# A change to a kernel

A Trainium2 kernel in raw Bass. Each change is traced through the code before it is run; then its result is given, and at the end why.

## The inputs

From the reference program:

~~~python
D_MODEL = 1024
BATCH = 1
SEQ = 512
DEPTH = 2
CTX_LEN = 256
GRID_W = 64
N_EVEN = (DEPTH + 1) // 2
N_ODD = DEPTH // 2
N_MOD = 9
D_FF = 2816
NORM_EPS = 1e-6
NEG_INF = -1e30
ROPE_BASE = 10000.0
NA_HEADS = 8
NA_HD = 64
NA_WIN_H = 8
NA_WIN_W = 16
NA_QB_W = 16
NA_KB_W = NA_QB_W + NA_WIN_W
NA_PROJ = 3 * NA_HEADS * NA_HD
DN_HEADS = 4
DN_DK = 128
DN_DV = 128
DN_CONV = 5
DN_CHUNK = 64
DN_QKV = DN_HEADS * (2 * DN_DK + DN_DV)
DN_PROJ = DN_QKV + DN_HEADS * DN_DV + 4 * DN_HEADS
EVEN_PROJ = NA_PROJ + DN_PROJ
EVEN_MIX_W = NA_HEADS * NA_HD + DN_HEADS * DN_DV
SWA_HEADS = 16
SWA_KV_HEADS = 4
SWA_HD = 64
SWA_WINDOW = 128
SWA_BLOCK = 128
ODD_PROJ = (SWA_HEADS + 2 * SWA_KV_HEADS) * SWA_HD
ODD_MIX_W = SWA_HEADS * SWA_HD
kernel_name = "hybrid_na_deltanet_swa_prefix_dit"
_drawn_inputs = setup_inputs
def setup_inputs(seed: int = 0) -> dict:
    key = jax.random.key(seed)
    ks = jax.random.split(key, 20)
    f32 = jnp.float32
    def nrm(k, shape, fan_in, gain=1.0):
        return jax.random.normal(k, shape, f32) * (gain * fan_in ** -0.5)
    dt = jnp.exp(jax.random.uniform(ks[14], (N_EVEN, 2, DN_HEADS), f32, math.log(1e-3), math.log(1e-1)))
    return {
        "x": jax.random.normal(ks[0], (BATCH, SEQ, D_MODEL), f32),
        "c": jax.random.normal(ks[1], (BATCH, D_MODEL), f32),
        "ctx": jax.random.normal(ks[2], (BATCH, CTX_LEN, D_MODEL), f32),
        "c_ctx": jax.random.normal(ks[3], (D_MODEL,), f32),
        "ada_w": nrm(ks[4], (DEPTH, D_MODEL, N_MOD * D_MODEL), D_MODEL, 0.5),
        "ada_b": 0.02 * jax.random.normal(ks[5], (DEPTH, N_MOD * D_MODEL), f32),
        "norm_g": 1.0 + 0.02 * jax.random.normal(ks[6], (DEPTH, 3, D_MODEL), f32),
        "ffn_w_up": nrm(ks[7], (DEPTH, 2, D_MODEL, 2 * D_FF), D_MODEL),
        "ffn_w_down": nrm(ks[8], (DEPTH, 2, D_FF, D_MODEL), D_FF),
        "even_w_in": nrm(ks[9], (N_EVEN, D_MODEL, EVEN_PROJ), D_MODEL),
        "even_w_out": nrm(ks[10], (N_EVEN, EVEN_MIX_W, D_MODEL), EVEN_MIX_W),
        "na_rpb": 0.1 * jax.random.normal(ks[11], (N_EVEN, NA_HEADS, 2 * NA_WIN_H - 1, 2 * NA_WIN_W - 1), f32),
        "dn_conv_w": nrm(ks[12], (N_EVEN, DN_CONV, DN_QKV), DN_CONV),
        "dn_a_log": jnp.log(jax.random.uniform(ks[13], (N_EVEN, 2, DN_HEADS), f32, 1.0, 16.0)),
        "dn_dt_bias": dt + jnp.log(-jnp.expm1(-dt)),
        "dn_norm_w": 1.0 + 0.02 * jax.random.normal(ks[15], (N_EVEN, DN_DV), f32),
        "odd_w_in": nrm(ks[16], (N_ODD, D_MODEL, ODD_PROJ), D_MODEL),
        "odd_w_out": nrm(ks[17], (N_ODD, ODD_MIX_W, D_MODEL), ODD_MIX_W),
        "swa_sink": jax.random.normal(ks[18], (N_ODD, SWA_HEADS), f32),
        "final_norm_g": 1.0 + 0.02 * jax.random.normal(ks[19], (D_MODEL,), f32),
    }
def setup_inputs(seed=0):
    import zlib
    import numpy as np
    out = dict(_drawn_inputs(seed))
    spreads = {}
    factors = {'norm_g': 7.243,
     'na_rpb': 23.609,
     'dn_norm_w': 8.0,
     'swa_sink': 8.0,
     'final_norm_g': 8.127}
    for name, (base, spread) in spreads.items():
        noise = np.random.default_rng([zlib.crc32(name.encode()), seed]).standard_normal(out[name].shape)
        drawn = base * np.exp(spread * noise) if base else spread * noise
        out[name] = __import__('jax').numpy.asarray(drawn.astype(out[name].dtype))
    for name, factor in factors.items():
        out[name] = (out[name] * factor).astype(out[name].dtype)
    return out
~~~

## The kernel

This version passes the check below. Parts that the changes do not touch are left out, as marked.

~~~python
import numpy as np
import concourse.bass as bass
from concourse import mybir
from contextlib import ExitStack
D = 1024
T_LAT, T_CTX = 512, 256
T = T_LAT + T_CTX
P = 128
KD = D // P
DEPTH = 2
N_MOD = 9
# ... lines 12 to 21 stand in the diff
HD = 64
GRID_W, ROWS = 64, T_LAT // 64
# ... lines 24 to 26 left out
RAW_SLOTS, SPLIT_SLOTS = 4, 3
ADA_BUFS = 3
ADA_FIRST = KD
ADA_LAG = 4
RAW_LEAD = 2
FUSED = 3
POOL_OUT = 2
NEG = -1e30
PROBS = 4
V_TILES = 9
PAIR = ("P1", "P2", "P3", "P4", "P5", "P6", "P7")
PAIR_QUARTER = {"P1": "A11", "P7": "A11", "P2": "A12", "P3": "A12", "P5": "A21", "P4": "A22"}
SUMS = {"P7": 1, "P6": 2, "P5": 3, "P3": 4}
LATE_NORMS = (0, 1, 2, 3, 4, 5)
TU = T + 2
U_CTX, SHIFT, U_LAT = 0, T_CTX, T_CTX + 2
WIDE, NARROW = TU // 2 + 1, TU // 2 - 1
AT = 512 - NARROW
# ... lines 45 to 60 stand in the diff
        items += [("down", layer, f, part, i) for i in (range(KD) if part else FIRST_DOWNS)]
    return items
def insert_before(items, match, extra):
    at = next(i for i, x in enumerate(items) if x[:len(match)] == match)
    return items[:at] + extra + items[at:]
def ada_chunks(layer, terms):
    return [(layer, t, j) for t in terms for j in range(KD)]
def ada_plan(items):
    plan = {}
    def over(chosen, chunks):
        for c, chunk in enumerate(chunks):
            for v in range(2):
# ... lines 73 to 92 stand in the diff
    s = [("start",)] + late(0, ffn_products(0, 0), FUSED)
    if mixers:
# ... lines 95 to 109 left out
    items = []
# ... lines 111 to 125 left out
def even_products():
# ... lines 127 to 152 left out
    units = attention_products(list(range(24)))
# ... lines 154 to 168 left out
RESIDUAL = ("down", "out")
QUARTERS = {"A11": ("gate", 0, "P7"), "A12": ("gate", 1, "P3"), "A21": ("up", 0, "P5"), "A22": ("up", 1, "P4")}
def weight_slots(items):
    out = []
    for x in items:
        if x[0] in ("gate", "up", "out", "proj"):
            out.append((x, KD, 16 if x[2] == "ab" else P))
# ... lines 176 to 182 stand in the diff
    freed, tenants, counts, places = [-1] * 2 * RAW_SLOTS, [None] * 2 * RAW_SLOTS, [0] * 2 * RAW_SLOTS, []
    for n, (x, k, w) in enumerate(slots):
# ... lines 185 to 195 left out
def weight_units(items, slots):
    sizes = {x: k * w for x, k, w in slots}
    units, last_in, at = [], {}, 0
# ... lines 199 to 209 left out
def build(nc, a, out, items):
# ... lines 211 to 213 left out
    slot_of = {x: n for n, (x, _, _) in enumerate(slots)}
    raw_place = raw_places(items, slots)
    units = weight_units(items, slots)
# ... lines 217 to 222 stand in the diff
    plan = ada_plan(items)
    ada_order = ada_chunks(0, [0]) + [c for i in sorted(plan) for c, v in plan[i] if not v]
    ada_no = {c: n for n, c in enumerate(ada_order)}
    term_no = {c[:2]: n for n, c in enumerate([c for c in ada_order[ADA_FIRST:] if c[2] == KD - 1])}
    on_dve = lambda n: 2 * max(n - 1, 0)
    norm_no = {x: i for i, x in enumerate([x for x in items if x[0] == "norm"])}
    glu_no = {x[1:]: i for i, x in enumerate([x for x in items if x[0] in ("up", "P3")])}
# ... lines 230 to 250 left out
    norm_of = lambda x: 3 * x[1] + 2 * x[2] if x[0] in ("gate", "up", "down") + PAIR else 3 * x[1] + 1
# ... lines 252 to 257 left out
    with ExitStack() as ctx:
# ... lines 259 to 264 left out
        wh = [sb(f"wh{i}", [P, KD * P], f32r) for i in range(SPLIT_SLOTS)]
        wl = [sb(f"wl{i}", [P, KD * P], f32r) for i in range(SPLIT_SLOTS)]
# ... lines 267 to 281 left out
        stats = sb("stats", [P, 2 * TU])
        sumsq, std = stats[:, 0:T], stats[:, T:2 * T]
        rstd = sb("rstd", [P, TU])
# ... lines 285 to 291 left out
        uh = ub("uh", [P, KD, TU], f32r)
        ul = ub("ul", [P, KD, TU], f32r)
# ... lines 294 to 351 left out
        uv = [[t[:, TU * i:TU * i + TU] for i in range(2)] for t in (stats, held)]
# ... lines 353 to 389 left out
        ada_summed = sem("ada_summed")
        ada_biased = sem("ada_biased")
        hi_split, lo_split = sem("hi_split"), sem("lo_split")
        product_done = sem("product_done")
# ... lines 394 to 397 left out
        pair_lo, summed, held_copied, quarter_added, t_added, t_high, t_low = (sem(n) for n in
# ... lines 399 to 413 left out
        masks_loaded, table_made, nv_loaded, nqk_loaded, m8_loaded, rope_loaded = (sem(n) for n in
# ... lines 415 to 437 left out
        def released(x):
# ... lines 439 to 468 left out
            return [({"norm": std_ready, "l2": l2_std,
                      "cum": cum_read, "dnA": lmat_done, "dnN": n_ready, "dnY": y_ready, "dnX": x_ready, "dnV": kd_ready,
# ... lines 471 to 476 stand in the diff
            if x[0] == "norm":
# ... lines 478 to 484 stand in the diff
        def late_bank(u):
# ... lines 486 to 521 left out
        tenants, before = {}, {}
# ... lines 523 to 548 left out
        def x_before(*match):
            at = next(i for i, x in enumerate(items) if x[:len(match)] == match)
# ... lines 551 to 601 left out
        def t_tiles(x, j):
            high, low = a_of(x)
            first, second = (width_of(cols) for cols in halves(x))
# ... lines 605 to 614 left out
        def ffn_no(x):
            return 2 * x[1] + x[2]
        def weight_tile(x, ring):
            _, n, h, _ = units[unit_of[x]]
            return ring[h // 2][:, QUARTER * (h % 2):QUARTER * (h % 2) + n]
        def pair_weight(x):
            if x[0] == "P6":
                return s2
            return raw_of(PAIR_QUARTER[x[0]], x)
        def raw_of(quarter, x):
            return raw_tile(slot_of[(quarter,) + x[1:]])
        def raw_tile(n):
            _, k, w = slots[n]
            b = raw_place[n][0]
            return raw[b // 2][:, QUARTER * (b % 2):QUARTER * (b % 2) + k * w]
        def unit_ahead(x):
            return 4 if x[0] in PAIR or x[0] == "down" else 2
        def issued(u, i):
            x, _, _, free_at = units[u]
            return number[x] <= i + unit_ahead(x) and free_at <= i
# ... lines 635 to 669 left out
        def score_parts(u, a_):
            at = first_score(u, a_)
# ... lines 672 to 720 left out
        def mod_terms(x, *terms):
            layer, s = x[1] // 3, x[1] % 3
            return max(term_no[layer, 3 * s + t] for t in terms) + 1
        def l2_after(x):
            if not l2_items:
                return None
            at = number[x]
            ahead = [j for j, y in enumerate(l2_items) if number[y] == at + 4]
            return ahead[0] if ahead else None
# ... lines 730 to 741 stand in the diff
                    T_LOWS.update({at("up", 1): 0, at("up", 2): 1, at("up", 3): 2, downs[0]: 3})
        silu_first_at, low_at = {}, {}
        for key in pair_no:
            i = number[("P3",) + key]
            low_at[items[i + 2] if items[i + 1][0] == "P6" else items[i + 1]] = ("P3",) + key
            i = number[("P5",) + key]
            silu_first_at[items[i - 1] if items[i - 1][0] == "P1" else items[i]] = ("P3",) + key
# ... lines 749 to 770 left out
        def _(sp):
            weights_asked = [0]
            def load_raw(last):
                for n in range(weights_asked[0], min(last + 1, len(slots))):
                    b, _, freed_by = raw_place[n]
                    for m in freed_by:
                        sp.wait_ge(*raw_freed(m))
                    src = a["w"][slot_at[n]:slot_at[n + 1]].rearrange("(p c) -> p c", p=P)
                    sp.dma_start(raw_tile(n), src).then_inc(raw_loaded[b], 16)
# ... lines 780 to 783 left out
            def load_ada_start(k):
                sp.dma_start(ada_start[k][:, :], a["ada_w"][ada_order[k]] if k else a["shift_w"]).then_inc(start_loaded[k], 16)
# ... lines 786 to 795 left out
            for dst, src in ((mean_w, "mean_w"), (ones_w, "ones_w"), (dn_w, "dn_w")):
                sp.dma_start(dst[:, :], a[src]).then_inc(const_loaded, 16)
            sp.dma_start(rows[:, :], a["rows"].to_broadcast([P, 40])).then_inc(const_loaded, 16)
# ... lines 799 to 804 stand in the diff
                sp.dma_start(bias_hbm[o, hd, r], toeplitz[:, hd, ROWS - 1 - r:2 * ROWS - 1 - r, 16 - 8 * o:48 - 8 * o]) \
                    .then_inc(table_made, 16)
# ... lines 807 to 831 left out
            asked = [ADA_FIRST]
            last_even = max((slot_of[x] for x in proj_order), default=0)
            def load_ada(last):
                upto = ADA_FIRST + sum(not v for i in plan if i <= last for _, v in plan[i])
                for n in range(asked[0], upto):
                    sp.wait_ge(ada_summed, on_dve(max(ADA_FIRST, n - ADA_BUFS + 1)))
# ... lines 838 to 843 stand in the diff
                    load_raw(min(slot_of[x] + lead, last_even) if lead else slot_of[x])
                if x[0] == "P1":
                    load_raw(slot_of[("A22",) + x[1:]])
                if x[0] in ("gate", "up", "P1", "P2") and x[1:3] == (0, 0) and "dnA" in no:
                    second = x[0] in ("up", "P2")
                    if x[5] == 2 and not second:
                        sp.wait_ge(rpb_scaled, 1)
                        sp.dma_start(rpb8.rearrange("h r c -> (h r) c"), rpb_s[0:120, :]).then_inc(rpb_loaded, 16)
# ... lines 852 to 863 stand in the diff
                    sp.dma_start(couple[:, :, :], a["couple"]).then_inc(masks_loaded, 16)
                if x == ("dnT", 0, 0):
                    sp.wait_ge(product_done, number[("proj", 0, "nv", 3)] + 1)
                    for half in (4, 5):
                        sp.wait_ge(raw_loaded[half], 16 * max((m for b, m, _ in raw_place[:last_even + 1] if b == half), default=0))
# ... lines 869 to 884 left out
                if x == ("dnO", LAST - 1, 1):
                    sp.wait_ge(product_done, number[("dnK", LAST - 1, 1)] + 1)
# ... lines 887 to 889 left out
                if x == ("dnV", LAST, 1):
                    sp.wait_ge(product_done, number[x] + 1)
                    for cols in (slice(0, P), slice(3 * P, 4 * P)):
                        load_nv(cols)
                if x == ("dnK", LAST, 1):
                    sp.wait_ge(product_done, number[x] + 1)
# ... lines 896 to 900 left out
                if x[0] == "proj" and x[1] == 0:
                    k = proj_order.index(x) - 12
                    if k == 0:
                        sp.wait_ge(table_made, 16 * 16 + 16 * 3 * ROWS * NA_HEADS)
                        sp.wait_ge(ada_summed, on_dve(ADA_FIRST + sum(not v for i, c in plan.items() if i < number[x] for _, v in c)))
# ... lines 906 to 916 left out
                if x[0] == "S" and 1 <= x[1] < 14:
                    sp.wait_ge(max_done, 2 * x[1])
                    load_bias(x[1] + 2)
                if x == ("proj", 1, "k", 0):
# ... lines 921 to 927 stand in the diff
                if i < POOL_OUT:
                    sp.wait_ge(out_ready_pool, POOL_OUT + i + 1)
# ... lines 930 to 934 left out
        def _(pool):
            nc.gpsimd.memset(eps[:, :], EPS).then_inc(constants_set, 1)
            nc.gpsimd.memset(rstd[:, SHIFT:SHIFT + 2], 1.0).then_inc(constants_set, 1)
            done = [FUSED]
# ... lines 939 to 945 stand in the diff
                                                weight_tile(x, wh).bitcast(f32), ALU.subtract).then_inc(lo_split, 1)
                    done[0] += 1
            def norm_heads(u):
                pool.wait_ge(inv_done, u + 1)
                for a_, normed in ((0, p0_normed), (1, p1_normed)):
                    nc.gpsimd.tensor_scalar(prob(u, a_), prob(u, a_), srec[:, u, a_:a_ + 1], 1.0, ALU.mult, ALU.mult).then_inc(normed, 1)
            for x in items:
                split_up_to(number[x])
                if x == ("spread",):
# ... lines 955 to 960 left out
                    for k in range(POOL_OUT):
                        nc.gpsimd.tensor_tensor(y_out[k], fin[k][:, :], fin[2][:, :], ALU.mult).then_inc(out_ready_pool, 1)
# ... lines 963 to 966 left out
                if x[0] == "dnA":
# ... lines 968 to 971 left out
                    nc.gpsimd.tensor_tensor(below_tile(x[1], d), decay_tile(x[1], d), over_heads(STRICT[d]), ALU.mult).then_inc(em_ready, 1)
# ... lines 973 to 1017 left out
        def _(act):
            done = [0]
            def split_unit():
                x, n, _, free_at = units[done[0]]
                if x[0] in SUMS:
                    act.wait_ge(summed, 4 * pair_no[x[1:]] + SUMS[x[0]])
                    src = pair_weight(x)
                else:
                    at = slot_of[(PAIR_QUARTER[x[0]],) + x[1:] if x[0] in PAIR else x]
                    b, m, _ = raw_place[at]
                    act.wait_ge(raw_loaded[b], 16 * m)
                    src = raw_tile(at)
# ... lines 1030 to 1036 left out
            def hold_product(x):
                if x[0] == "P1":
                    act.wait_ge(t_low, KD * ffn_no(x) + KD)
                q, cols = pair_no[x[1:]], columns_of(x)
                act.wait_ge(product_done, number[x] + 1)
# ... lines 1042 to 1044 left out
                else:
                    kept = {"P1": t1, "P6": u2, "P5": u4}[x[0]][:, 0:width_of(cols)]
                    if q:
                        act.wait_ge(quarter_added, 3 * q - 3 + {"P1": 1, "P5": 2, "P6": 3}[x[0]])
# ... lines 1049 to 1054 left out
            def silu_second(x):
                act.wait_ge(product_done, number[x] + 1)
# ... lines 1057 to 1059 left out
            def glu_high(x):
                act.wait_ge(glu_done, glu_no[x[1:]] + 1)
                high = a_of(x)[0]
                if lat_only(x):
                    nc.scalar.activation(high[:, x[4], 0:T_LAT], pieces(x, af)[0][1], ACT.Copy).then_inc(a_hi, 1)
# ... lines 1065 to 1078 stand in the diff
                ins.then_inc(t_high, 1)
            def square(m, i):
# ... lines 1081 to 1100 left out
            def o_roots(first, last):
                act.wait_ge(o_summed, last)
# ... lines 1103 to 1110 left out
            def y_high(x):
                u = x[1]
                act.wait_ge(product_done, number[x] + 1)
                dst, src = y_target(uh if u < 24 else ah, u), y_source(group_bank(x), u)
# ... lines 1115 to 1134 left out
            def finish_product(x):
# ... lines 1136 to 1138 left out
                parts = pieces(x)
# ... lines 1140 to 1189 left out
                else:
# ... lines 1191 to 1193 left out
                    if x[2] == "k":
                        _, t, b = parts[0]
                        nc.scalar.activation(sw_k[:, x[3], T_LAT:T], t, ACT.Identity, bias=b)
                    _, t, b = parts[-1]
# ... lines 1198 to 1213 left out
            for k in range(KD):
# ... lines 1215 to 1228 left out
                shift_high(0, k, uh).then_inc(shift_hi, 1)
                square(0, k)
            for x in items:
# ... lines 1232 to 1238 left out
                    hold_product(x)
                elif x[0] == "P3":
# ... lines 1241 to 1247 stand in the diff
                    last = segs_of(x)[-1][1]
                    act.wait_ge(product_done, i + 1)
# ... lines 1250 to 1383 left out
        def _(dve):
# ... lines 1385 to 1469 left out
            def gated_second(x):
                dve.wait_ge(silu_done, silu_no[("second",) + x[1:]] + 1)
                gated_half(x, 1).then_inc(glu_done, 1)
            def quarter_sum(x):
                q = pair_no[x[1:]]
                a11, a12, a21, a22 = (pair_weight((m,) + x[1:]) for m in ("P1", "P2", "P5", "P4"))
                if x[0] == "P6":
                    dve.wait_ge(summed, 4 * q + 1)
                    dve.wait_ge(t_low, KD * ffn_no(x) + KD)
                    if q:
                        dve.wait_ge(pair_lo, pair_low_no[x] - len(PAIR) + 1)
                    nc.vector.tensor_tensor(s2, a22, a11, ALU.subtract).then_inc(summed, 1)
                elif x[0] == "P7":
                    for kind in QUARTERS:
                        b, m, _ = raw_place[slot_of[(kind,) + x[1:]]]
                        dve.wait_ge(raw_loaded[b], 16 * m)
                    dve.wait_ge(pair_lo, pair_low_no[("P1",) + x[1:]] + 1)
                    if q:
                        dve.wait_ge(summed, 4 * q)
                    nc.vector.tensor_tensor(a11, a11, a21, ALU.subtract).then_inc(summed, 1)
                elif x[0] == "P5":
                    dve.wait_ge(summed, 4 * q + 2)
                    nc.vector.tensor_tensor(a21, a21, a22, ALU.add).then_inc(summed, 1)
                else:
# ... lines 1494 to 1513 stand in the diff
                (ua, ub), (va, vb) = ([t[:, cols] for cols in halves(x)] for t in uv[j % 2])
                for high, low, src in zip(*t_tiles(x, j), (ub, ua, va)):
                    ins = nc.vector.tensor_tensor(low, src, high.bitcast(f32), ALU.subtract)
                ins.then_inc(t_low, 1)
            def t_make(x, s):
                m = norm_of(x)
                if m:
                    dve.wait_ge(mod_ready, mod_terms(("norm", m), 0, 1))
# ... lines 1522 to 1527 stand in the diff
                        cols = u_cols(lo, hi)
                        nc.vector.scalar_tensor_tensor(out=t[:, cols], in0=h[:, k, lo:hi], scalar=term[:, scale, k, v:v + 1],
                                                       in1=rstd[:, cols], op0=ALU.mult, op1=ALU.mult)
# ... lines 1531 to 1537 stand in the diff
                nc.vector.tensor_tensor(vb, vb, ub, ALU.subtract).then_inc(t_added, 1)
                dve.wait_ge(t_added, n + 1)
                nc.vector.tensor_tensor(ub, ub, near, ALU.subtract).then_inc(t_added, 1)
                dve.wait_ge(t_added, n + 2)
                nc.vector.tensor_tensor(near, near, vb, ALU.add).then_inc(t_added, 1)
                dve.wait_ge(t_added, n + 3)
# ... lines 1544 to 1550 stand in the diff
                dve.wait_ge(t_high, KD * ffn_no(x) + HALF_K + j + 1)
                for t, k in zip(uv[j % 2], (j, HALF_K + j)):
                    ins = nc.vector.tensor_tensor(low[:, k, cols], t[:, cols], high[:, k, cols].bitcast(f32), ALU.subtract)
                ins.then_inc(t_low, 1)
            def finish_product(x):
                scale_product(x)
                parts = pieces(x)
# ... lines 1558 to 1563 left out
            def conv_taps(c):
# ... lines 1565 to 1567 left out
                for n, j in enumerate((0, 1, 3, 4)):
# ... lines 1569 to 1571 left out
                    for (lo, hi), t, _ in pieces(proj_order[c]):
                        first, last = lo - min(sh, 0), hi - max(sh, 0)
# ... lines 1574 to 1577 left out
            def gates():
                dve.wait_ge(gate_chain, 5)
                nc.vector.scalar_tensor_tensor(out=decay[:, :, :], in0=ab[:, :, 0:8], scalar=0.0, in1=sp_a[:, :, :],
                                               op0=ALU.max, op1=ALU.add).then_inc(gate_chain, 1)
# ... lines 1582 to 1674 left out
            def ada_half(c, v):
                layer, t, j = c
# ... lines 1677 to 1688 left out
            def y_lows(u):
                dve.wait_ge(y_hi, group_of(u) + 1)
                high, low = (uh, ul) if u < 24 else (ah, al)
                dst, src, hi = y_target(low, u), y_source(group_bank(("O", u)), u), y_target(high, u)
# ... lines 1693 to 1708 left out
            def ada_term(layer, t):
                m = term_no[layer, t]
                spread_out = lambda v: v.unsqueeze(2).to_broadcast([P, KD, 2])
# ... lines 1712 to 1748 left out
            for x in items:
# ... lines 1750 to 1753 left out
                if x[0] == "P6":
                    gate_first(x)
                elif x[0] == "P4":
# ... lines 1757 to 1763 stand in the diff
                        u_lows(x, down_at(x) - 2)
                    if down_at(x) < HALF_K:
                        t_make(x, HALF_K + down_at(x))
                        t3_sum(x, down_at(x))
                if x[0] == "norm":
                    m = norm_no[x]
                    dve.wait_ge(std_ready, m + 1)
                    if x == final:
                        nc.vector.reciprocal(rstd[:, 0:T_LAT // P], std[:, 0:T_LAT // P]).then_inc(rstd_ready, 1)
# ... lines 1773 to 1781 left out
                elif x[0] == "spread":
                    dve.wait_ge(product_done, i + 1)
                    dve.wait_ge(lo_split, len(low_no))
                    for k in range(POOL_OUT, KD):
                        nc.vector.scalar_tensor_tensor(out=y_out[k], in0=h[:, k, 0:T_LAT], scalar=norm_g[:, 3 * DEPTH, k:k + 1],
                                                       in1=banks_of(x)[:, 0:T_LAT], op0=ALU.mult, op1=ALU.mult).then_inc(out_ready, 1)
# ... lines 1788 to 1927 left out
                elif x[0] in RESIDUAL:
                    k = x[-1]
                    last = x == residuals[-1]
# ... lines 1931 to 1957 left out
                if x == ("S", 1):
                    o_inverses(1, DNY_EARLY, STEPS)
# ... lines 1960 to 1966 stand in the diff
                        ada_term(*c[:2])
        @block.tensor
        def _(pe):
            def dense_step(x, k, xh, xl):
                n, pair = slot_of[x], banks_of(x)
# ... lines 1972 to 1978 left out
            def pair_dense(x):
                bank, fresh = bank_cols(x, columns_of(x)), x[0] in ("P1", "P2", "P7")
                high, low = weight_tile(x, wh), weight_tile(x, wl)
                pe.wait_ge(pair_lo, pair_low_no[x] + 1)
                if x[0] == "P1":
                    pe.wait_ge(t_low, KD * ffn_no(x) + KD)
# ... lines 1985 to 1991 left out
            def dense(x, xh, xl, ready=None):
                pe.wait_ge(lo_split, low_no[x] + 1)
# ... lines 1994 to 1998 left out
            def open_down(y):
                for z in before[y]:
                    for signal in released(z):
                        pe.wait_ge(*signal)
# ... lines 2003 to 2009 stand in the diff
                    dense_step(x, k, *a_of(x))
                for y in others:
                    open_down(y)
                    for k in range(begun(y)):
# ... lines 2014 to 2024 stand in the diff
                    pe.wait_ge(c_ready, 1)
                if k >= 2:
# ... lines 2027 to 2035 left out
            for x in items:
# ... lines 2037 to 2041 left out
                if x == ("start",):
# ... lines 2043 to 2049 left out
                    for k in range(KD):
                        pe.wait_ge(late_lo, k + 1)
                        pe.wait_ge(shift_lo, k + 1)
                        for y in fused:
                            if k == 0:
                                pe.wait_ge(lo_split, low_no[y] + 1)
# ... lines 2056 to 2097 left out
                elif x in slot_of:
# ... lines 2099 to 2105 left out
                        pe.wait_ge(y_lo, 6 if x[1] == 0 else 22)
                        pe.wait_ge(dny_lo, STEPS)
# ... lines 2108 to 2114 stand in the diff
                    src = a_of(x) if x[0] == "down" else u_of(x)
                    dense(x, *src, ready=ready).then_inc(product_done, 1)
# ... lines 2117 to 2255 left out
                elif x[0] == "S":
# ... lines 2257 to 2261 left out
                    for part, parts in enumerate(zip(score_parts(u, 0), score_parts(u, 1))):
# ... lines 2263 to 2265 left out
                        for a_ in range(2):
                            at, k = parts[a_]
                            ins = nc.tensor.matmul(psum[:, at:at + k.shape[1]], attention(u, a_)[0], k, start=True, stop=True)
                    ins.then_inc(product_done, 1)
                elif x[0] == "PT":
                    u, n = x[1], width(x[1]) // P
                    for a_, normed_by in ((0, p0_normed), (1, p1_normed)):
                        pe.wait_ge(normed_by, u + 1)
                        for c in range(n):
                            j = n * a_ + c
                            if wide(u) and u % 2 and j in (0, 4) and ("S", u + 2) in number:
                                pe.wait_ge(max_done, 2 * (u + 2) + 1 + j // 4)
# ... lines 2278 to 2295 left out
def weight_of(x, n, inputs):
    if x[0] in ("gate", "up") or x[0] in QUARTERS:
        kind, half = QUARTERS.get(x[0], (x[0], None))[:2]
        w = inputs["ffn_w_up"][x[1], x[2]]
# ... lines 2300 to 2307 stand in the diff
    return [(2 * (t // per) + a) * per + t % per for a in range(2)]
def mixer_weight(x, inputs):
    if x[0] == "proj" and x[1] == 0:
        w, i = inputs["even_w_in"][0], x[3]
        first = {"nq": 0, "nk": 512, "nv": 1024, "dq": NA_PROJ, "dk": NA_PROJ + 512, "dv": NA_PROJ + 1024,
                 "z": NA_PROJ + DN_QKV, "ab": NA_PROJ + DN_QKV + DN_HEADS * P}[x[2]]
# ... lines 2314 to 2318 left out
        first = SWA_HEADS * HD + (0 if x[2] == "k" else SWA_KV * HD)
# ... lines 2320 to 2325 left out
def constants():
# ... lines 2327 to 2336 left out
    for jb in (0, 1, 3):
# ... lines 2338 to 2341 left out
        m8.append(np.tile(np.where(ok, 0.0, NEG * HD ** 0.5), (ROWS, ROWS)))
# ... lines 2343 to 2356 left out
def layouts(inputs, items):
# ... lines 2358 to 2360 left out
    parts = [feature_major(weight_of(y, n, inputs)).reshape(-1) for n, (y, _, _) in enumerate(weight_slots(items))]
# ... lines 2362 to 2378 left out
def kernel(**inputs):
    import concourse.bacc as bacc
    from concourse.bass_utils import run_bass_kernel_spmd
    inputs = {k: np.asarray(v) for k, v in inputs.items()}
    items = schedule()
# ... lines 2384 to 2391 left out
~~~

## The check

Each version is built for the chip and then run in the instruction-level simulator with its race detector on. The run must end, and the outputs must be finite and agree with the reference within bounds. A version can fail by a data race, a semaphore race, a deadlock, NaN or inf, wrong values, a read of memory that it has not written, or a refusal by the build. The simulator fills memory that was never written with NaN and refuses most reads of bytes that still belong to an earlier tile.

## Change 1, to the kernel above

~~~diff
--- before.py
+++ after.py
@@ -12,10 +12,9 @@
 D_FF = 2816
 FFC = D_FF // P
 PARTS = [4, 2, 4, 4, 4, 4]
-CLASSIC = 4
+FIRST_PARTS = [4, 4, 2, 4, 4, 4]
 HALF_K = KD // 2
 QUARTER = HALF_K * P
-T_STEPS = 7 * HALF_K
 EPS = 1e-6
 LAT, CTX = (0, T_LAT), (T_LAT, T)
 NA_HEADS, DN_HEADS, SWA_HEADS, SWA_KV = 8, 4, 16, 4
@@ -45,16 +44,23 @@
 FIRST_DOWNS = (0, 4, 1, 5, 2, 6, 3, 7)
 def segments(layer, f):
     return [LAT] if (layer, f) == (DEPTH - 1, 1) else [LAT, CTX]
+def parts_of(x):
+    return FIRST_PARTS if x[1:3] == (0, 0) else PARTS
+def classic_part(x):
+    return 1 if x[1:3] == (0, 0) else 0
+def classic_pairs(x):
+    return sum(parts_of(x)[:classic_part(x) + 1])
 def ffn_products(layer, f):
     items = []
-    chunks = [(layer, f, part, c, sum(PARTS[:part]) + c) for part, n in enumerate(PARTS) for c in range(n)]
-    for part, n in enumerate(PARTS):
+    parts, classic = (of(("", layer, f)) for of in (parts_of, classic_pairs))
+    chunks = [(layer, f, part, c, sum(parts[:part]) + c) for part, n in enumerate(parts) for c in range(n)]
+    for part, n in enumerate(parts):
         for key in [x for x in chunks if x[2] == part]:
             j = key[-1]
-            if j < CLASSIC:
+            if j < classic:
                 items += [("gate",) + key, ("up",) + key]
                 continue
-            if j == CLASSIC:
+            if j == classic:
                 items += [("P1",) + key, ("P2",) + key]
             after = [(kind,) + chunks[j + 1] for kind in ("P1", "P2")] if j + 1 < FFC else []
             items += [("P6",) + key, ("P7",) + key] + after[:1] + [("P5",) + key] + after[1:] + [("P4",) + key, ("P3",) + key]
@@ -73,20 +79,26 @@
                 plan.setdefault(chosen[len(chosen) * (2 * c + v) // (2 * len(chunks))], []).append((chunk, v))
     def shares(x):
         if x[0] == "down":
-            return 2 if x[3] + 1 < len(PARTS) else 0
+            full = x[3] + 1 < len(PARTS) and parts_of(x)[x[3]] == HALF_K
+            return 2 if full and x[3] != classic_part(x) else 0
+        if x[3] <= classic_part(x):
+            return 1 if x[3] else 0
         return {"P7": 1, "P5": 1}.get(x[0], 0)
-    kinds = ("gate", "up", "down") + PAIR
+    def within(layer, f):
+        return [i for i, x in enumerate(items) if x[0] in ("gate", "up", "down") + PAIR and x[1:3] == (layer, f)]
     def ahead_of_downs(layer, f):
-        at = [i for i, x in enumerate(items) if x[0] in kinds and x[1:3] == (layer, f)]
+        at = within(layer, f)
         return at[:next(k for k, i in enumerate(at) if items[i][0] == "down")]
-    def later_parts(layer, f):
-        at = [i for i, x in enumerate(items) if x[0] in kinds and x[1:3] == (layer, f) and x[3]]
-        return [i for i in at for _ in range(shares(items[i]))]
+    def spread_out(layer, f):
+        return [i for i in within(layer, f) for _ in range(shares(items[i]))]
+    def outs(layer):
+        return [i for i, x in enumerate(items) if x[:2] == ("out", layer)]
     over(ahead_of_downs(0, 0)[FUSED:], ada_chunks(0, [2]))
-    over(later_parts(0, 0), ada_chunks(0, range(3, 8)))
-    over(ahead_of_downs(0, 1), ada_chunks(0, [8]))
-    over(later_parts(0, 1), ada_chunks(1, range(4)))
-    over(later_parts(1, 0), ada_chunks(1, range(4, N_MOD)))
+    over(spread_out(0, 0), ada_chunks(0, range(3, 8)))
+    over(outs(0), ada_chunks(0, [8]))
+    over(spread_out(0, 1), ada_chunks(1, range(4)))
+    over(spread_out(1, 0), ada_chunks(1, range(4, 8)))
+    over(outs(1), ada_chunks(1, [8]))
     return plan
 def schedule(mixers=True):
     late = lambda m, products, n=1: products[:n] + [("norm", m)] + products[n:]
@@ -176,7 +188,7 @@
         elif x[0] == "P1":
             out += [((a,) + x[1:], HALF_K, P) for a in QUARTERS]
         elif x[0] == "down":
-            out.append((x, PARTS[x[3]], P))
+            out.append((x, parts_of(x)[x[3]], P))
     return out
 def raw_places(items, slots):
     number = {x: i for i, x in enumerate(items)}
@@ -217,6 +229,7 @@
     unit_of = {x: u for u, (x, _, _, _) in enumerate(units)}
     low_no = {x: n for n, x in enumerate([x for x, _, _, _ in units if x[0] not in PAIR])}
     pair_low_no = {x: n for n, x in enumerate([x for x, _, _, _ in units if x[0] in PAIR])}
+    vector_lows = [x for x, _, _, _ in units[FUSED:] if x[0] in ("gate", "up", "down") + PAIR or (x[0] == "out" and x[2] >= 2)]
     pair_no = {x[1:]: n for n, x in enumerate([x for x in items if x[0] == "P1"])}
     slot_at = np.concatenate([[0], np.cumsum([P * k * w for _, k, w in slots])]).tolist()
     number = {x: i for i, x in enumerate(items)}
@@ -471,6 +484,15 @@
                       "dnU": vn_ready, "dnO": o_ready, "dny": dny_read, "vt": v_read, "rope": rope_done, "abt": ab_read}[kind], n)]
         def down_at(x):
             return x[4] if x[3] else FIRST_DOWNS.index(x[4])
+        def makes(x):
+            return 2 if norm_of(x) == 0 else 1
+        def t_start(x):
+            ffns = sorted({y[1:3] for y in items if y[0] == "P1"})
+            return sum((5 + 2 * makes(("",) + f)) * HALF_K for f in ffns if f < x[1:3])
+        def t_made(x, j):
+            return t_start(x) + (4 + makes(x)) * j
+        def u_made(x, j):
+            return t_made(x, HALF_K) + (1 + makes(x)) * j
         def segs_of(x):
             if x[0] in ("gate", "up", "down") + PAIR:
                 return segments(x[1], x[2])
@@ -478,7 +500,7 @@
                 return [LAT] if x[1] >= 5 else [LAT, CTX]
             return [LAT] if x[:2] == ("out", 1) or x[:3] == ("proj", 1, "q") else [LAT, CTX]
         def down_banks(x):
-            p, last = down_at(x) % 3, sum(PARTS[:x[3] + 1]) - 1
+            p, last = down_at(x) % 3, sum(parts_of(x)[:x[3] + 1]) - 1
             return (4 + 2 * p, 5 + 2 * p) if p < 2 else (last % 2, 3)
         def wide(u):
             return u >= 24 and 0 < (u - 24) // KD < 3
@@ -730,12 +752,13 @@
         T_MAKE, T_HIGHS, T_LOWS = {}, {}, {}
         for layer in range(DEPTH):
             for f in range(2):
-                at = lambda kind, j: (kind, layer, f, 0, j, j)
-                downs = [("down", layer, f, 0, i) for i in FIRST_DOWNS]
+                part = classic_part(("", layer, f))
+                at = lambda kind, j: (kind, layer, f, part, j, sum(parts_of(("", layer, f))[:part]) + j)
+                downs = [("down", layer, f, part, 0)]
                 if (layer, f) == (0, 0):
-                    T_MAKE.update({at("up", 1): 0, at("gate", 2): 1, at("gate", 3): 2, at("up", 3): 3})
-                    T_HIGHS.update({at("gate", 2): 0, at("up", 2): 1, at("up", 3): 2, downs[0]: 3})
-                    T_LOWS.update({at("up", 2): 0, at("gate", 3): 1, downs[0]: 2, downs[1]: 3})
+                    T_MAKE.update({at("gate", 0): 0, at("gate", 1): 1, at("gate", 2): 2, at("gate", 3): 3})
+                    T_HIGHS.update({at("up", 0): 0, at("up", 1): 1, at("up", 2): 2, at("up", 3): 3})
+                    T_LOWS.update({at("gate", 1): 0, at("gate", 2): 1, at("gate", 3): 2, downs[0]: 3})
                 else:
                     T_MAKE.update({at("up", 0): 0, at("gate", 1): 1, at("gate", 2): 2, at("gate", 3): 3})
                     T_HIGHS.update({at("gate", 1): 0, at("up", 1): 1, at("up", 2): 2, at("up", 3): 3})
@@ -799,6 +822,7 @@
             sp.dma_start(conv_w[:, :, :], a["conv_w"]).then_inc(const_loaded, 16)
             sp.dma_start(rpb_s[0:120, :], a["rpb"]).then_inc(rpb_loaded, 16)
             windows = [(o, r, hd) for o in range(3) for r in range(ROWS) for hd in range(NA_HEADS)]
+            windows_due = []
             def table(c):
                 sp.dma_start(toeplitz[c], rpb8[:, :, 15 - c:63 - c]).then_inc(table_made, 16)
             def window(o, r, hd):
@@ -838,6 +862,8 @@
                     sp.dma_start(ada_w[n % ADA_BUFS][:, :], a["ada_w"][ada_order[n]]).then_inc(ada_loaded[n % ADA_BUFS], 16)
                 asked[0] = max(asked[0], upto)
             for x in items:
+                if x[:1] + x[2:] == ("out", 0):
+                    sp.wait_ge(max_done, 2 * (16 if x[1] == 0 else 56))
                 load_ada(number[x] if x[0] == "norm" and norm_no[x] else number[x] - ADA_LAG)
                 if x in slot_of:
                     lead = RAW_LEAD if x[0] == "proj" and x[1] == 0 else 0
@@ -852,12 +878,13 @@
                         sp.wait_ge(rpb_loaded, 32)
                     if 2 <= x[5] < 10:
                         table(2 * x[5] - 4 + second)
-                    elif windows and x[5] >= 10:
-                        if x[5] == 10 and not second:
-                            sp.wait_ge(table_made, 16 * 16)
-                        for wnd in windows[:8]:
-                            window(*wnd)
-                        windows = windows[8:]
+                    elif x[5] == 10 and not second:
+                        sp.wait_ge(table_made, 16 * 16)
+                        windows_due = windows
+                if x[0] in PAIR + ("down",) and x[1:3] == (0, 0):
+                    for wnd in windows_due[:2]:
+                        window(*wnd)
+                    windows_due = windows_due[2:]
                 if x == ("proj", 0, "dq", 0):
                     sp.wait_ge(h_updated, KD * len(PARTS))
                     sp.dma_start(masks[:, :, :], a["masks"]).then_inc(masks_loaded, 16)
@@ -921,7 +948,7 @@
                     sp.wait_ge(h_updated, res_no[x_before("proj", 1)] + 1)
                     for dst, src in ((rope_c, "rope_c"), (rope_s, "rope_s"), (rope_p, "rope_p")):
                         sp.dma_start(dst[:, :], a[src]).then_inc(rope_loaded, 16)
-                    sp.wait_ge(ada_summed, on_dve(len(ada_order)))
+                    sp.wait_ge(ada_summed, on_dve(ADA_FIRST + sum(not v for i, c in plan.items() if i < number[x] for _, v in c)))
                     for i in range(3):
                         sp.dma_start(wmask[i], a[f"wmask{i}"]).then_inc(wmask_loaded, 16)
             for i in (2, 3, 0, 4, 5, 6, 1, 7):
@@ -939,7 +966,7 @@
             def split_up_to(i):
                 while done[0] < len(units) and number[units[done[0]][0]] <= i + unit_ahead(units[done[0]][0]):
                     x, n, _, _ = units[done[0]]
-                    if x in low_no:
+                    if x not in vector_lows:
                         pool.wait_ge(lo_split, low_no[x])
                         pool.wait_ge(hi_split, done[0] + 1)
                         nc.gpsimd.tensor_tensor(weight_tile(x, wl), raw_tile(slot_of[x]),
@@ -1065,14 +1092,14 @@
                 else:
                     nc.scalar.activation(high[:, x[4], :], af[:, :], ACT.Copy).then_inc(a_hi, 1)
             def t_highs(x, j):
-                act.wait_ge(t_added, T_STEPS * ffn_no(x) + 5 * j + 5)
+                act.wait_ge(t_added, t_made(x, j + 1))
                 (ua, ub), (va, vb) = ([t[:, cols] for cols in halves(x)] for t in uv[j % 2])
                 for dst, src in zip(t_tiles(x, j)[0], (ub, ua, va)):
                     ins = nc.scalar.activation(dst, src, ACT.Copy)
                 ins.then_inc(t_high, 1)
             def u_highs(x, j):
-                act.wait_ge(t_added, T_STEPS * ffn_no(x) + 5 * HALF_K + 2 * j + 2)
-                act.wait_ge(product_done, number[("down",) + x[1:3] + (0, 0)])
+                act.wait_ge(t_added, u_made(x, j + 1))
+                act.wait_ge(product_done, number[("down",) + x[1:3] + (classic_part(x), 0)])
                 cols = slice(halves(x)[0].start, TU)
                 for t, k in zip(uv[j % 2], (j, HALF_K + j)):
                     ins = nc.scalar.activation(u_of(x)[0][:, k, cols], t[:, cols], ACT.Copy)
@@ -1241,7 +1268,7 @@
                     silu_second(x)
                 if x[0] == "down" and x in T_HIGHS:
                     t_highs(x, T_HIGHS[x])
-                if x[0] == "down" and x[3] == 0 and down_at(x) < HALF_K:
+                if x[0] == "down" and x[3] == classic_part(x) and down_at(x) < HALF_K:
                     u_highs(x, down_at(x))
                 if x[0] == "norm":
                     m = norm_no[x]
@@ -1494,20 +1521,24 @@
                     dve.wait_ge(summed, 4 * q + 3)
                     dve.wait_ge(pair_lo, pair_low_no[("P2",) + x[1:]] + 1)
                     nc.vector.tensor_tensor(a12, a12, s2, ALU.subtract).then_inc(summed, 1)
-            pair_units = [x for x, _, _, _ in units if x[0] in PAIR]
             low_done = [0]
             sums_ahead = {}
-            for n, x in enumerate(pair_units):
+            for n, x in enumerate(vector_lows):
                 if x[0] in ("P6", "P5", "P3"):
-                    sums_ahead.setdefault(n if x[5] == CLASSIC else n - 1, []).extend([("P7",) + x[1:], x] if x[0] == "P6" else [x])
-            def pair_lows(i):
-                while low_done[0] < len(pair_units) and issued(unit_of[pair_units[low_done[0]]], i):
-                    x = pair_units[low_done[0]]
-                    for y in sums_ahead.get(low_done[0], []):
+                    first = x[5] == classic_pairs(x)
+                    before_low = x if first else [y for y in vector_lows[:n] if y[0] in PAIR][-1]
+                    sums_ahead.setdefault(before_low, []).extend([("P7",) + x[1:], x] if x[0] == "P6" else [x])
+            def weight_lows(i):
+                while low_done[0] < len(vector_lows) and issued(unit_of[vector_lows[low_done[0]]], i):
+                    x = vector_lows[low_done[0]]
+                    for y in sums_ahead.get(x, []):
                         quarter_sum(y)
+                    if x in low_no:
+                        dve.wait_ge(lo_split, low_no[x])
                     dve.wait_ge(hi_split, unit_of[x] + 1)
-                    nc.vector.tensor_tensor(weight_tile(x, wl), pair_weight(x), weight_tile(x, wh).bitcast(f32),
-                                            ALU.subtract).then_inc(pair_lo, 1)
+                    src, done = (raw_tile(slot_of[x]), lo_split) if x in low_no else (pair_weight(x), pair_lo)
+                    nc.vector.tensor_tensor(weight_tile(x, wl), src, weight_tile(x, wh).bitcast(f32),
+                                            ALU.subtract).then_inc(done, 1)
                     low_done[0] += 1
             def t_lows(x, j):
                 dve.wait_ge(t_high, KD * ffn_no(x) + j + 1)
@@ -1522,6 +1553,15 @@
                 if s >= 2:
                     dve.wait_ge(t_low, KD * ffn_no(x) + s - 1)
                 term, j = mod[:, m // 3, :, :, :], s % HALF_K
+                if m == 0:
+                    for t, k in zip(uv[j % 2], (j, HALF_K + j)):
+                        ins = nc.vector.tensor_tensor(t, uh[:, k, :].bitcast(f32), ul[:, k, :].bitcast(f32), ALU.add)
+                    ins.then_inc(t_added, 1)
+                    dve.wait_ge(t_added, (t_made(x, s) if s < HALF_K else u_made(x, j)) + 1)
+                    for t in uv[j % 2]:
+                        ins = nc.vector.tensor_tensor(t, t, rstd[:, :], ALU.mult)
+                    ins.then_inc(t_added, 1)
+                    return
                 shift, scale = 3 * (m % 3), 3 * (m % 3) + 1
                 for t, k in zip(uv[j % 2], (j, HALF_K + j)):
                     for v, (lo, hi) in enumerate(segs_of(x)):
@@ -1531,7 +1571,7 @@
                     ins = nc.vector.tensor_copy(t[:, SHIFT:U_LAT], term[:, shift, k, :])
                 ins.then_inc(t_added, 1)
             def t_sums(x, j):
-                n = T_STEPS * ffn_no(x) + 5 * j + 1
+                n = t_made(x, j) + makes(x)
                 (ua, ub), (va, vb) = ([t[:, cols] for cols in halves(x)] for t in uv[j % 2])
                 near = ua[:, 0:width_of(halves(x)[1])]
                 dve.wait_ge(t_added, n)
@@ -1544,7 +1584,7 @@
                 nc.vector.tensor_tensor(va, va, ua, ALU.subtract).then_inc(t_added, 1)
             def t3_sum(x, j):
                 ub, vb = (t[:, halves(x)[1]] for t in uv[j % 2])
-                dve.wait_ge(t_added, T_STEPS * ffn_no(x) + 5 * HALF_K + 2 * j + 1)
+                dve.wait_ge(t_added, u_made(x, j) + makes(x))
                 nc.vector.tensor_tensor(ub, vb, ub, ALU.subtract).then_inc(t_added, 1)
             def u_lows(x, j):
                 (high, low), cols = u_of(x), slice(halves(x)[0].start, TU)
@@ -1757,7 +1797,7 @@
                     up_halves(x)
                 if x in low_at:
                     gated_low(low_at[x])
-                if x[0] == "down" and x[3] == 0:
+                if x[0] == "down" and x[3] == classic_part(x):
                     if x in T_LOWS:
                         t_lows(x, T_LOWS[x])
                     if 2 <= down_at(x) < HALF_K + 2:
@@ -1960,7 +2000,7 @@
                     o_norms(DNY_EARLY, STEPS)
                 if x in dny_low_at and x != ("PT", 0):
                     y_low(dny_low_at[x])
-                pair_lows(i)
+                weight_lows(i)
                 for c, v in plan.get(i, []):
                     ada_half(c, v)
                     if v and c[2] == KD - 1:
@@ -2003,7 +2043,7 @@
                 pe.wait_ge(lo_split, low_no[y] + 1)
             def first_downs(x, others):
                 first = glu_no[next(y for y in items if y[0] in ("up", "P3") and y[1:4] == x[1:4])[1:]]
-                last = PARTS[x[3]] - 1
+                last = parts_of(x)[x[3]] - 1
                 pe.wait_ge(lo_split, low_no[x] + 1)
                 for k in range(last):
                     pe.wait_ge(a_lo, first + k + 1)
@@ -2014,11 +2054,11 @@
                         dense_step(y, k, *a_of(y))
                 pe.wait_ge(a_lo, first + last + 1)
             def begun(y):
-                n = PARTS[y[3]]
+                n = parts_of(y)[y[3]]
                 if down_at(y) == 0:
                     return n - 1
                 if down_at(y) == 1:
-                    return n - 1 if y[3] == 0 else min(n - 1, 2)
+                    return n - 1 if y[3] <= classic_part(y) else min(n - 1, 2)
                 return int(n == 2 and down_at(y) == 2)
             def start_scale(k):
                 if k == 0:
@@ -2108,7 +2148,7 @@
                     if x[0] == "down" and begun(x):
                         if down_at(x) == 0:
                             first_downs(x, [y for y in items[i + 1:i + 3] if begun(y)])
-                        for k in range(begun(x), PARTS[x[3]]):
+                        for k in range(begun(x), parts_of(x)[x[3]]):
                             ins = dense_step(x, k, *a_of(x))
                         ins.then_inc(product_done, 1)
                         continue
@@ -2300,8 +2340,8 @@
         c = x[5] * P + (D_FF if kind == "up" else 0)
         return w[:, c:c + P] if half is None else w[QUARTER * half:QUARTER * half + QUARTER, c:c + P]
     if x[0] == "down":
-        r = sum(PARTS[:x[3]]) * P
-        return inputs["ffn_w_down"][x[1], x[2]][r:r + PARTS[x[3]] * P, x[4] * P:(x[4] + 1) * P]
+        r = sum(parts_of(x)[:x[3]]) * P
+        return inputs["ffn_w_down"][x[1], x[2]][r:r + parts_of(x)[x[3]] * P, x[4] * P:(x[4] + 1) * P]
     return mixer_weight(x, inputs)
 def query_heads(t):
     per = SWA_HEADS // SWA_KV
~~~

### Trace

1. Hunks in order.
 - `FIRST_PARTS`, `parts_of`, `classic_part` and `classic_pairs` replace `CLASSIC` and `T_STEPS`. FFN (0,0) gets two classic parts.
 - `ada_plan` moves ada chunks, some onto the `out` items.
 - `vector_lows` moves many low splits from Pool to DVE (`lo_split`, `wl`).
 - `makes`, `t_start`, `t_made` and `u_made` give new `t_added` thresholds.
 - `T_MAKE`, `T_HIGHS` and `T_LOWS` are re-keyed.
 - SP: bias windows are spread out, `max_done` is awaited at `out` 0, and the wmask wait is reduced.
 - `t_make` for m == 0 reads `uh`, `ul` and `rstd` instead of `h` and the modulation term.
 - Downs, `begun` and the host weights use `parts_of`.

2. Parts. FIRST_PARTS = 4+4+2+4+4+4 = 22, and PARTS = 4+2+4+4+4+4 = 22. `classic_pairs` is 8 for (0,0) and 4 elsewhere. `weight_slots`, `dense_step` ranges and `weight_of` all use the same function, so host rows and slot sizes agree. `down_banks` takes last = sum-1, which is 7 for part 1. The shapes close.

3. Low splits. Pool keeps units outside `vector_lows` and waits `pool.wait_ge(lo_split, low_no[x])`. DVE takes the rest, those in `low_no` after `dve.wait_ge(lo_split, low_no[x])`. Could two engines increment `lo_split` out of order? Each increment n+1 follows a wait for n, so the sequence is strict. The `hi_split` wait covers the high tile, and `done[0]` on Pool still steps over every unit. Operands are SBUF fp32, legal for DVE. `sums_ahead` is keyed by the item itself, and its predecessor is picked among PAIR units. This closes.

4. SP waits. At `("out", 0, 0)` the value is 2*16 and at `("out", 1, 0)` it is 2*56. `max_done` grows by 2 per unit (`2 * x[1]`), and `y_lo` of 6 and 22 fits 24 + 32 = 56 units. The waits are reachable because those S items precede the outs. The wmask wait counts plan entries before `proj 1 k 0`. Those entries were already asked for through `load_ada(number[x] - ADA_LAG)`. No cycle appears in the printed lines.

5. Bias windows. There are 3*8*8 = 192 windows, two per PAIR/down item of (0,0) once x[5] == 10 has passed. From there (0,0) has chunks 10..21 with seven products each, plus the downs of four parts: about 80 + 32 = 112 items, enough for 96. The later wait for `16 * 16 + 16 * 3 * ROWS * NA_HEADS` can be met.

6. New make for m == 0. DVE writes `uv = uh + ul` (inc 1), waits, then multiplies by `rstd` (inc 1). The shift columns of `rstd` are 1.0 from the Pool memset. In the second round `t_make(4+j)` reads k = j and 4+j, and `u_highs(j)` overwrites those same k only after `t_added` reaches `u_made(x, j+1)`. The source therefore survives until used. Inside (0,0) the real item has x[0] = "gate", "up" or "down", so `norm_of` = 0 and `makes` = 2.

7. Counting `t_added` in (0,0). `t_sums` adds 4 per j (the old 5 per j less one make). The first phase gives 4*(4+2) = 24. The second gives 4*(2+1) = 12. The total is 36. `t_made(x,4)` = 24 and `u_made(x,4)` = 36, so FFN (0,0) agrees with itself.

8. The base for the next FFN. `t_start` is `sum((5 + 2 * makes(("",) + f)) * HALF_K for f in ffns if f < x[1:3])`. For x in (0,1) the only f is (0,0), so the argument is `("", 0, 0)`. What does `makes` return for it? It tests `norm_of(x) == 0`. The printed `norm_of` is `3 * x[1] + 2 * x[2] if x[0] in ("gate", "up", "down") + PAIR else 3 * x[1] + 1`. The first field is "", which is not in that tuple, so the else arm gives 3*0+1 = 1. Hence `makes` = 1 and the term is 7*4 = 28, whereas step 7 counted 36 real increments.

9. Consequence in FFN (0,1), where m = 2 and each make adds 1.
 - After (0,0), `t_added` is 36. `t_make(x,0)` at `up 0` brings it to 37.
 - `t_sums(x,0)` computes n = 28 + 0 + 1 = 29 and waits `dve.wait_ge(t_added, n)`. This is already met by the 36, so the following subtraction reads `va`/`vb`/`ub` with nothing waiting on the make that wrote them. The next waits, n+1 = 30 and so on, are also already met while the in-place chain depends on each result.
 - The Trainium skill's VectorE page states that DRAIN does not make a same-engine read-after-write safe. The code relies on these waits for exactly that.
 - On ACT, `t_highs(x,0)` waits `t_made(x,1)` = 28 + 5 = 33, below 36. This `t_added` wait therefore does not order ACT's read of `uv[0]` after DVE's make and four sums, which reach only 41. Here the engines are different.

10. Does another wait cover ACT? The printed body of `t_highs` has only the `t_added` wait before its three copies. Its call at `gate 1` is in a loop whose gate lines are partly left out. `t_lows` waits for `t_high`, which follows ACT. The second phase is short too: `u_made(x,1)` = 28+20+2 = 50 against a real 58. The lag of 8 persists through (1,0) and (1,1), since every later sum contains the same f. A threshold that is too low cannot hang anything.

11. Remaining places. `T_MAKE` keys for (0,0) use part 1 and j = 4+local, matching the item tuples. `downs = [("down", layer, f, part, 0)]` exists in both orders. `a_of`, `t_tiles`' full body and `raw_freed` are left out, so the buffer choice for part 1 cannot be judged.

12. Weighing. FFN (0,0) looks consistent. The first fault met is in FFN (0,1): stale `t_added` thresholds, 8 too low, leave DVE's sums and ACT's `u_highs` copies of `uv` unordered with their writers. Values might or might not differ by timing, but the race detector should report the unordered accesses first. The forecast is a data race on the `stats`/`held` tiles.

Verdict before the run: it fails with a data race (chance of passing: 4 in 100).

### Result

The version failed with a data race.

~~~text
RaceCondition: Single-core race (core 0)
READ(stats) without proper synchronization with prior op WRITE(stats) which is DVE instruction #1493, but this READ is only synchronized with DVE instructions through #1488.
Prior Instruction I-11095 : DVE TensorScalarPtr out=[dt.float32@stats_set+1028:[[1540, 128], [1, 512]]] in=[dt.float32@h_set+3072:[[6144, 128], [1, 512]], dt.float32@mod_set+120:[[288, 128], [1, 1]], dt.float32@rstd_set+258:[[770, 128], [1, 512]]] op0=AluOpType.mult reverse0=False op1=AluOpType.mult reverse1=False apply_transpose=False is_tensor_scalar_addr=False is_scalar_tensor_tensor=True is_tensor_tensor_scan=False negate_second_output=False 
Current Instruction I-11099 : DVE TensorTensor wait:S[t_added]>=29 out=[dt.float32@stats_set+1156:[[1540, 128], [1, 384]]] in=[dt.float32@stats_set+1156:[[1540, 128], [1, 384]], dt.float32@stats_set+386:[[1540, 128], [1, 384]]] op=AluOpType.subtract  update:S[t_added]++1
~~~

## Trying a fix

Steps 8 and 9 found it. I-11099 on `stats` waits `t_added` for 29, its own threshold, where the real count needs 37; write #1493 lies past synchronized #1488. `makes` must recognise (0,0) in the `""` tuple too, so mending it corrects every later base.

~~~diff
--- before.py
+++ after.py
@@ -486,5 +486,5 @@
             return x[4] if x[3] else FIRST_DOWNS.index(x[4])
         def makes(x):
-            return 2 if norm_of(x) == 0 else 1
+            return 2 if x[1:3] == (0, 0) else 1
         def t_start(x):
             ffns = sorted({y[1:3] for y in items if y[0] == "P1"})
~~~

`t_start` becomes 36 for FFN (0,1), then 64 and 92, so sums and high copies wait for their real producers. Thresholds inside (0,0) stay unchanged, and the raised ones equal increments already issued, so no new deadlock is expected. The main risk is a later fault that the first race hid: moved ada chunks, the reduced wmask wait or the low splits. Chance of passing: 77 in 100.

The patched version passed the check.

The run confirms the repaired `t_added` base: no race is left in the check, which was not run on a chip. The patch cures the fault. The waits rise to the real counts, the doubled make of FFN (0,0) stays, and no part of the change is given up. The bases 36, 64 and 92 recount correctly. The moved ada chunks, the wmask wait and the low splits passed together with everything else; no run tested any of them alone.

## Why change 1 failed

A wait orders a read after a write only when its count cannot be reached before an increment that shows that write complete. The rule comes from the message, and the Trainium skill's VectorE page adds that DRAIN does not make a same-engine read-after-write safe.

Before the change, `T_STEPS` was a constant 7 * 4 = 28 and every make incremented once, so the base matched the increments in every FFN.

Intervening DVE ops may hide the named pair on a chip, but the later sum waits are met early too, and so is the wait of ACT's `u_highs`, so a chip is likely harmed (not run).

The trace in hindsight. The forecast before the run was right, and by the real cause. Steps 7 and 8 decided it, and step 9 predicted the wait that the message prints. One slip there: "the following subtraction reads `va`/`vb`/`ub`"; the first subtraction reads only `vb` and `ub`. The counts that steps 9 and 10 give for ACT hold on a recount. The ACT hazard, that of `u_highs`, has the same cause, and the patched version does not have it. Its pass settles, for the simulator, the doubts on low splits, windows, SP waits and the part 1 buffers of step 11. Steps 4, 10 and 11 leaned on left-out lines.

To carry over. When fixed semaphore bases become sums of a per-stage count, evaluate the count with the exact placeholder arguments passed and compare the total with the increments the stage really makes.
